# A change to a kernel

A Trainium2 kernel in Tile. Each change is traced through the code before it is run; then its result is given, and at the end why.

## The inputs

From the reference program:

~~~python
D_MODEL = 1024
BATCH = 1
SEQ = 256
DEPTH = 1
CHUNK = 64
N_META = 16
HEAD_DIM = 64
Q_BLOCK = 128
POOL_WINDOWS = (2, 4, 8, 16)
N_POOL_GROUPS = 4
POOL_WIDTH = D_MODEL // 4
POOL_GROUP = POOL_WIDTH // N_POOL_GROUPS
FOX_HEADS = (3 * D_MODEL // 8) // HEAD_DIM
FOX_WIDTH = FOX_HEADS * HEAD_DIM
SB_HEADS = (3 * D_MODEL // 8) // HEAD_DIM
SB_WIDTH = SB_HEADS * HEAD_DIM
MIX_WIDTH = POOL_WIDTH + FOX_WIDTH + SB_WIDTH
IN_WIDTH = POOL_WIDTH + 3 * FOX_WIDTH + FOX_HEADS + 3 * SB_WIDTH
IN_SPLITS = (
    POOL_WIDTH,
    POOL_WIDTH + FOX_WIDTH,
    POOL_WIDTH + 2 * FOX_WIDTH,
    POOL_WIDTH + 3 * FOX_WIDTH,
    POOL_WIDTH + 3 * FOX_WIDTH + FOX_HEADS,
    POOL_WIDTH + 3 * FOX_WIDTH + FOX_HEADS + SB_WIDTH,
    POOL_WIDTH + 3 * FOX_WIDTH + FOX_HEADS + 2 * SB_WIDTH,
)
D_FF = ((8 * D_MODEL // 3 + 255) // 256) * 256
EPS = 1e-6
D_MIX = D_MODEL
D_RWKV = D_MIX // 2
D_NSA = D_MIX - D_RWKV
RWKV_HEADS = D_RWKV // HEAD_DIM
NSA_KV_HEADS = 2
def setup_inputs(seed=0):
    out = dict(first_inputs(seed))
    for name, value in second_inputs(seed + 1).items():
        if name != "x":
            out[name + "_2"] = value
    return out
def setup_inputs(seed=0):
    import zlib
    import numpy as np
    out = dict(_drawn_inputs(seed))
    spreads = {}
    factors = {'norm1_g_2': 3.236,
     'rwkv_k_k_2': 46.632,
     'rwkv_k_a_2': 4.785,
     'rwkv_lnx_w_2': 55.032,
     'rwkv_lnx_b_2': 200.0,
     'nsa_pe_k_2': 92.756,
     'nsa_pe_v_2': 24.672,
     'norm2_g_2': 13.166,
     'norm_f_g_2': 22.39}
    for name, (base, spread) in spreads.items():
        noise = np.random.default_rng([zlib.crc32(name.encode()), seed]).standard_normal(out[name].shape)
        drawn = base * np.exp(spread * noise) if base else spread * noise
        out[name] = __import__('jax').numpy.asarray(drawn.astype(out[name].dtype))
    for name, factor in factors.items():
        out[name] = (out[name] * factor).astype(out[name].dtype)
    return out
~~~

## The kernel

This version passes the check below. Parts that the changes do not touch are left out, as marked.

~~~python
import bisect
import numpy as np
import concourse.bass as bass
import concourse.tile as tile
from concourse import mybir
F32 = mybir.dt.float32
F32R = mybir.dt.float32r
BF16 = mybir.dt.bfloat16
AF = mybir.ActivationFunctionType
OP = mybir.AluOpType
AX = mybir.AxisListType
PSUM = bass.MemoryType.PSUM
P = 128
D = 1024
KD = D // P
T = 256
NM = 16
TT = T + NM
DFF = 2816
KF = DFF // P
EPS = 1e-6
NEG = -float(2.0 ** 100)
VEC = {}
# ... lines 24 to 36 left out
def _cst_layout():
    off = 0
# ... lines 39 to 45 stand in the diff
    return off
NCST = _cst_layout()
CSB = {"ident": 0, "maskkq": 128, "maskqk": 256, "alibi": 384, "slope": 640}
NCSB = 640 + 8 * 128
LEVELS = (16, 32)
HEADS2 = [(g, p) for p in range(4) for g in range(2)]
def _constants():
    c = np.zeros((P, NCST), np.float32)
    def put(name, a):
        o, n = CST[name]
        c[:a.shape[0], o:o + n] = a
    i = np.arange(P)
# ... lines 58 to 63 stand in the diff
    lt = (i[:, None] < i[None, :]).astype(np.float32)
    le = (i[:, None] <= i[None, :]).astype(np.float32)
    put("tri2", np.concatenate([lt, le], 1))
# ... lines 67 to 75 left out
    for q in range(2):
        t = q * P + i
        ok[:, q] = t >= 31
        for x, (g, p) in enumerate(HEADS2):
            for n in range(15):
                e = 16 * n + 31
# ... lines 82 to 99 stand in the diff
    import ml_dtypes
    c = np.zeros((P, NCSB), np.float32)
    i = np.arange(P)
    c[:, 0:P] = np.eye(P)
# ... lines 104 to 106 left out
    rel = P + i[:, None] - k[None, :]
# ... lines 108 to 111 left out
def _colblocks(w, nk, cols):
    k = w.reshape(nk, P, -1)
    out = []
    for c in cols:
        out.append(np.ascontiguousarray(k[:, :, c].transpose(1, 0, 2)).reshape(P, -1))
    return out
def pack(inputs):
# ... lines 119 to 125 left out
    def put(name, arr):
        o, n = VEC[name]
        v[:, o:o + n] = arr.reshape(n, P).T
# ... lines 129 to 134 left out
    o, _ = VEC["invw"]
# ... lines 136 to 142 left out
    w_in = a["w_in"][0]
    u0, qf, kf, vf, fl, qs, ks, vs = 0, 256, 640, 1024, 1408, 1414, 1798, 2182
    ar = np.arange(P)
    order = []
    for p in range(3):
        order += [qs + P * p, ks + P * p, vs + P * p]
    for p in range(3):
# ... lines 150 to 156 stand in the diff
        s = 64 * (g % 2)
        pb[s:s + 64, g // 2, s:s + 64] = pw[g]
    r["poolw"] = pb.reshape(P, 2 * P)
    wo = a["w_out"][0].reshape(KD, P, D)
# ... lines 161 to 164 left out
    def ffn(tag, wg, wu, wd):
        gu = np.stack([wg.reshape(KD, P, KF, P), wu.reshape(KD, P, KF, P)], 0)
# ... lines 167 to 187 left out
    r["w_in2"] = np.stack(_colblocks(w2, KD, tile_cols))
# ... lines 189 to 193 left out
    def cw1(w):
# ... lines 195 to 213 left out
NOW = "now"
SLACK = 0.5
LAG = {"PE": 0.2, "ACT": 0.27, "DVE": 0.26, "POOL": 0.21, "DMA": 1.95}
class Weaver:
    def __init__(self, alloc, banks):
        self.alloc = alloc
        self.free = {t: [0.0] * n for t, n in banks.items()}
        self.now = 0.0
        self.keys = {}
        self.tasks = []
        self.n = 0
        self.cur = [0, 0, None, None, 0.0]
        self.busy = {e: [] for e in LAG}
        self.done = {}
        self.used = {}
# ... lines 229 to 234 stand in the diff
        if n.startswith("xt"):
            f, m = ap.offset // TT, ap.shape[1] if len(ap.shape) == 3 else 1
        elif n.startswith(("raw0_", "hi0_", "lo0_")):
            f, m = ap.offset // 256, max(1, ap.shape[1] // 256)
# ... lines 239 to 249 left out
    def on(self, *aps):
        return ("t", self.avail("PE", aps))
# ... lines 252 to 284 left out
    def op(self, eng, outs, ins, cost, floor=0.0):
        fin = self.place(eng, max(floor, self.floor, self.avail(eng, ins), self.reads(eng, outs)), cost)
# ... lines 287 to 291 left out
        self.cur[4] = max(self.cur[4], fin + LAG[eng])
# ... lines 293 to 295 left out
        self.now = self.start + cost
# ... lines 297 to 299 left out
    def spawn(self, gen, prio):
        self.n += 1
        self.tasks.append([prio, self.n, gen, ("t", self.now), 0.0])
    def signal(self, key, last=False):
        self.keys[key] = max(self.now, self.cur[4]) if last else self.now
# ... lines 305 to 310 stand in the diff
        b = self.alloc(tag)
        self.tag[b.tensor.name] = tag
        return b
    def rel(self, b):
        n = b.tensor.name
        self.free[self.tag[n]].append(self.used[n][0] + 0.25)
    def ready(self, t):
        st = t[3]
# ... lines 319 to 350 left out
class Engine:
    def __init__(self, W, eng, name):
        self.W, self.eng, self.name = W, eng, name
# ... lines 354 to 374 left out
    def __getattr__(self, op):
        f = getattr(self.eng, op)
        def call(*a, **kw):
            W = self.W
            aps = [x for x in list(a) + list(kw.values()) if hasattr(x, "tensor")]
            if op == "dma_start":
# ... lines 381 to 383 left out
                fin = W.place("DMA", max(W.floor, W.avail("DMA", aps[1:]), W.reads("DMA", aps[:1])) + 1.4, b / 360e3)
# ... lines 385 to 400 left out
def build(tc, A, out, dbg=None):
    nc = tc.nc
    pools = []
    def pool(name, **kw):
        cm = tc.tile_pool(name=name, bufs=1, **kw)
        pools.append(cm)
        return cm.__enter__()
    cst = pool("cst")
    wp = pool("wp")
# ... lines 410 to 416 stand in the diff
        n = 1
        for d in shape[1:]:
            n *= d
        tag = "t" if n <= 64 else "s" if n <= TT else "b"
        return sl.tile(shape, dt, name=f"{tag}_{uid[0]}", tag=tag, bufs=NSLOT[tag])
    def alloc(tag):
        uid[0] += 1
# ... lines 424 to 430 stand in the diff
    lastid = [0]
    def mark(n):
        W.cat = n
    def note(cat, r):
        if dbg is not None and "_marks" in dbg:
            dbg["_marks"].append((int(r.ins.name[2:]), cat))
    def mm(o, lhsT, rhs, start, stop):
        n = 1
# ... lines 439 to 446 stand in the diff
        W.pe(o, (i,), 0.109)
        W.emit(lambda: nc.tensor.transpose(o, i, idn))
# ... lines 449 to 454 left out
    def act(o, i, func, floor=0.0, **kw):
        scalar.floor = ph["t"] if func in TABLE else floor
        scalar.activation(o, i, func, **kw)
        if func in TABLE:
            ph["last"] = max(ph["last"], W.start + 0.01)
    stt = vector.scalar_tensor_tensor
    tt = vector.tensor_tensor
    tsc = vector.tensor_scalar
    ptt = gpsimd.tensor_tensor
    xt = cst.tile([P, KD, TT], F32, name="xt")
# ... lines 465 to 471 stand in the diff
    ones = cst.tile([P, P], F32, name="ones")
    mone = cst.tile([P, P], F32, name="mone")
    selm = cst.tile([P, 64], F32, name="selm")
    fo = cst.tile([P, TT], F32, name="fo")
# ... lines 476 to 481 left out
    def V(name, i=0, n=1, rows=P):
        o, _ = VEC[name]
        return vec[:rows, o + i:o + i + n]
    def C(name, rows=P):
        o, n = CST[name]
        return ct[:rows, o:o + n]
# ... lines 488 to 494 stand in the diff
    def plan_ffn(t):
# ... lines 496 to 503 stand in the diff
    ptr = {"raw": 0, "split": 0, "use": 0}
    POOLSPLIT = 0
    NRAW, NSPLIT, AHEAD = 4, 4, 7
    def raw_load(i):
        name, j, n = plan[i]
        raw = wp.tile([P, 1024], F32, name=f"raw{i}", tag="raw", bufs=NRAW)
        sync.dma_start(raw[:, :n], A[name][j][:, :n])
# ... lines 511 to 516 stand in the diff
        lo = wp.tile([P, 1024], F32R, name=f"lo{i}", tag="lo", bufs=NSPLIT)
        act(hi[:, :n], raw[:, :n], AF.Copy, floor=W.now)
        tt(lo[:, :m], raw[:, :m], hi[:, :m].bitcast(F32), OP.subtract)
        if m < n:
            ptt(lo[:, m:n], raw[:, m:n], hi[:, m:n].bitcast(F32), OP.subtract)
        blocks[i] = hi, lo
    def prefetch(u):
        while ptr["raw"] < min(len(plan), u + AHEAD):
            raw_load(ptr["raw"])
            ptr["raw"] += 1
# ... lines 527 to 536 stand in the diff
        act(hi, src, AF.Copy)
        tt(lo, src, hi.bitcast(F32), OP.subtract)
    def scaled(hi, lo, src, g):
        act(hi, src, AF.Copy, scale=g)
        stt(lo, src, g, hi.bitcast(F32), OP.mult, OP.subtract)
    def mm3(o, wh, wl, xh, xl, start, stop):
        mm(o, wh, xl, start, False)
        mm(o, wh, xh, False, False)
        mm(o, wl, xh, False, stop)
    def rsqrt(o, p, scale, eps):
        t = slot([P, TT])
        r, n = o.shape[0], o.shape[-1]
        act(t[:r, :n], p, AF.Ln, bias=V(eps, rows=r), scale=scale)
        act(o, t[:r, :n], AF.Exp, scale=-0.5)
    class Norm:
# ... lines 552 to 554 left out
        def add(self, h, scale=1.0):
            sq = slot([P, TT])[:, :self.N]
            act(sq, h, AF.Square, scale=scale)
            if self.acc is not None:
                n = slot([P, TT])[:, :self.N]
                tt(n, self.acc, sq, OP.add)
                sq = n
            self.acc = sq
    def pairs(n=TT):
        return [slot([P, n], F32R) for _ in range(KD)], [slot([P, n], F32R) for _ in range(KD)]
# ... lines 565 to 570 stand in the diff
        mark("dense " + src)
        for i in range(KD):
            c = i * P
            mm3(b[:, :N], hi[:, c:c + P], lo[:, c:c + P], xh[i][:, n0:n0 + N], xl[i][:, n0:n0 + N], i == 0, i == KD - 1)
# ... lines 575 to 589 stand in the diff
    ah, al = pairs()
    nrm1 = Norm(TT)
    raw = wp.tile([P, 1024], F32, name="raw0", tag="raw", bufs=NRAW)
    hi0 = wp.tile([P, 1024], F32R, name="hi0", tag="hi", bufs=NSPLIT)
    lo0 = wp.tile([P, 1024], F32R, name="lo0", tag="lo", bufs=NSPLIT)
# ... lines 595 to 616 left out
    for _ in range(14):
        mm(warm[:, :P], ones, ones, True, True)
    r1 = slot([P, TT])
# ... lines 620 to 634 left out
    def v_task(m, p):
        yield from W.wait((m, "v", p))
# ... lines 637 to 651 left out
    def head_norm(m, p, o, gain, dst):
        sq = slot([P, T])
# ... lines 654 to 666 left out
    def pv_task(m, p, gain, dst):
        yield from W.wait((m, "vn", p), (m, "p", p, 0), (m, "p", p, 1), (m, "p0"))
# ... lines 669 to 684 left out
    def sb_t0():
        z0 = yield from W.bank("x")
        kbd = []
        for p in range(3):
            yield from W.wait(("sb", "q", p), ("sb", "k", p))
# ... lines 690 to 698 left out
        yield from W.wait(*[("sb", "tot", p, h) for p in range(3) for h in range(2)])
# ... lines 700 to 709 left out
    def sb_head(p, h):
        yield from W.wait(("sb", "q", p), ("sb", "k", p))
        z = yield from W.bank("x")
        mark("mix1")
        qT, kT = st1["sb", "q", p], st1["sb", "k", p]
# ... lines 715 to 728 left out
        mm(z[:, 0:256], C("negtri"), sp[:, 0:256], False, False)
        mm(z[:, P:256], mone, sp[:, 256:384], False, False)
        mm(z[:, 256:384], C("negtri"), sp[:, 256:384], False, True)
        a = slot([P, 384])
        act(a, z[:, :384], AF.Exp)
# ... lines 734 to 747 stand in the diff
        act(fe[:6], fe[:6], AF.Exp, scale=-1.0)
        act(fe[:6], fe[:6], AF.Ln, bias=1.0)
        stt(fz[:6], fz[:6], 0.0, fe[:6], OP.min, OP.subtract)
        cc = slot([P, TT])
# ... lines 752 to 759 stand in the diff
        yield from W.wait(("fx", "q", p), ("fx", "k", p), "c")
        z = yield from W.bank("x")
        mark("mix1")
# ... lines 763 to 777 stand in the diff
        for t, (c0, n) in enumerate(spans):
            vector.tensor_reduce(st[:, t:t + 1], z[:, c0:c0 + n], AX.X, OP.max, negate=True)
        for t, (c0, n) in enumerate(spans):
            act(e[:, c0:c0 + n], z[:, c0:c0 + n], AF.Exp, bias=st[:, t:t + 1], accum_out=st[:, 2 + t:3 + t])
# ... lines 782 to 799 left out
    def fox_t0():
        yield from W.wait(*[("fx", "p0t", i) for i in range(6)])
# ... lines 802 to 810 left out
    def pool_task(j):
        yield from W.wait(("u", j))
# ... lines 813 to 837 left out
    def out_proj(src, j, k0, nk, nf, mh, ml, after=None):
        hi, lo = None, None
        for fo_ in range(nf):
            f = nf * j + fo_
            b = yield from W.bank("mm", "x")
            if hi is None:
                hi, lo = take(src, j if src != "w_out2" else j + (4 if k0 else 0))
# ... lines 845 to 853 left out
    def rstd_task(nrm, key, r, lat, then=None):
# ... lines 855 to 863 left out
    def ffn(t, bh, bl, r, key, after):
        gh, gl = [], []
        keep = {}
        def gate_evac(b):
# ... lines 868 to 873 left out
        def up_evac(b):
            u = slot([P, T])
            tt(u, b, keep["g"], OP.mult)
            H = slot([P, 2, T], F32R)
# ... lines 878 to 897 stand in the diff
    r2 = slot([P, T])
    rf = slot([P, T])
    rc = slot([P, T])
    omu = cst.tile([P, 14], F32, name="omu")
    gg = cst.tile([P, KD], F32, name="gg")
    rccol = cst.tile([P, 2], F32, name="rccol")
    da = slot([P, T])
    dg = slot([P, T])
    rw = [K() for _ in range(4)]
# ... lines 907 to 934 left out
    def shift_evac(o, idx):
        def ev(b):
            pp = slot([P, TT])
            gpsimd.memset(pp[:, 0:1], 0.0)
            tt(pp[:, 1:T + 1], b, rc, OP.mult)
            d = slot([P, T])
            act(d, pp[:, 0:T], AF.Copy, scale=V("mu", idx))
            stt(o, pp[:, 1:T + 1], omu[:, idx:idx + 1], d, OP.mult, OP.add)
            W.signal(("p", idx), True)
        return ev
# ... lines 945 to 950 left out
    def lora_task(p):
        c = rw[p]
        yield from W.wait(("p", 12), "tab_sig")
# ... lines 954 to 957 left out
        yield from W.wait("tanh")
        b = yield from W.bank("x")
        b2 = yield from W.bank("x")
# ... lines 961 to 971 left out
    def dg_task():
        yield from W.wait(("p", 13), "tab_sig")
        act(dg, dg, AF.Sigmoid)
        sig_done()
    def knorm_task(p):
        c = rw[p]
        yield from W.wait(("p", 4 + p))
        c.nrm = slot([P, T])
        act(c.nrm, c.k, AF.Square, scale=V("kk", p))
# ... lines 981 to 986 left out
        yield from W.wait("tab_exp")
# ... lines 988 to 990 left out
    def prep_task(p):
        c = rw[p]
        yield from W.wait(("lora", p), ("kn", p), "tab_exp")
        cs = slot([P, T])
        vector.tensor_tensor_scan(cs, C("scanm"), c.sw, 0.0, OP.mult, OP.add)
# ... lines 996 to 1016 left out
    def matx_task(p):
        c = rw[p]
        yield from W.wait(("a", p))
# ... lines 1020 to 1034 left out
    def prep2_task(p):
        c = rw[p]
        yield from W.wait(("a", p), ("p", p))
# ... lines 1038 to 1051 left out
        yield from W.wait(("p", 8 + p))
# ... lines 1053 to 1066 left out
    inv = {}
    def mats_task(p):
        c = rw[p]
        yield from W.wait(("ar", p))
        ys = []
# ... lines 1072 to 1090 left out
        yield from W.wait(("vn", p))
# ... lines 1092 to 1104 left out
    def inv_task():
        yield from W.wait(*[("x", p) for p in range(4)])
# ... lines 1107 to 1117 left out
        for n, zz in (("n", t), ("t", w)):
            d = tc.dram_tile([P, 256], F32, name=f"inv{n}")
            sync.dma_start(bass.AP(tensor=d.tensor, offset=d.offset, ap=[[256, 8], [2048, 16], [1, 256]]), zz.rearrange("p a b -> p (a b)"))
            o = slot([P, 16, 16])
            sync.dma_start(o, bass.AP(tensor=d.tensor, offset=d.offset, ap=[[16, P], [2048, 16], [1, 16]]))
            inv[n] = o
# ... lines 1124 to 1159 stand in the diff
                b = yield from W.bank("x")
                mark("rwkvtri")
                for h in range(2):
                    transpose(b[:, h * P:h * P + P], Tt[:, h], ident)
# ... lines 1164 to 1167 left out
        c.Tt[q] = Tt
        W.signal(("tri", p, q))
    def solve_task(p):
# ... lines 1171 to 1173 left out
        for q in range(2):
            yield from W.wait(("tri", p, q), ("fy", p, q), ("vn", p))
            Tt, fy = c.Tt[q], c.fy[q]
            b = yield from W.bank("x")
            mark("rwkvsolve")
            if q:
                mm(b[:, 0:P], c.ar[:, q, 0], s1, True, False)
                F = slot([P, P])
                tt(F, b[:, 0:P], fy[:, 0:P], OP.add)
                yield
                mark("rwkvsolve")
            else:
                F = fy
# ... lines 1187 to 1193 stand in the diff
                mm(b[64:P, T + 64 * h:T + 64 * h + 64], c.xa[h][0:64, q, 64:P], Uq[0:64, s], q == 0 and h == 0, True)
            F2 = slot([P, P])
            tt(F2[64:P], b[64:P, T:T + P], F[64:P, 0:P], OP.add)
            yield
# ... lines 1198 to 1204 stand in the diff
            if q == 0:
                b = yield from W.bank("x")
                mark("rwkvsolve")
                mm(b[:, :P], c.vn[:, 1, 1], c.vn[:, 0, 0], True, False)
                mm(b[:, :P], c.vn[:, 1, 0], Uq, False, True)
# ... lines 1210 to 1218 left out
        ys = slot([P, T])
        for q in range(2):
            tt(ys[:, q * P:q * P + P], y[:, q * P:q * P + P], c.fy[q][:, P:T], OP.add)
        W.rel(y)
# ... lines 1223 to 1243 stand in the diff
        split(ys, mh2[4 + p], ml2[4 + p])
        W.signal(("mix2", 4 + p), True)
    st2 = {}
    qT = [slot([P, T]) for _ in range(4)]
    kk2 = slot([P, 2, T])
    mh2, ml2 = mix_tiles()
    def cmp_evac(j):
        def ev(b):
            z = slot([P, 3, P])
            zd = slot([P, 2, P])
            tt(zd, b.rearrange("p (t r) -> p r t", r=2), rc.rearrange("p (t r) -> p r t", r=2), OP.mult)
            sync.dma_start(z[:, 2], A["pe"][j])
            gpsimd.tensor_copy(z[0:64, 0], zd[0:64, 0])
            gpsimd.tensor_copy(z[64:P, 1], zd[64:P, 1])
            sync.dma_start(z[64:P, 0], zd[0:64, 1])
            sync.dma_start(z[0:64, 1], zd[64:P, 0])
# ... lines 1260 to 1294 stand in the diff
        W.rel(b)
        act(h, x, AF.Square)
        tsc(h, h, 0.044715, 1.0, OP.mult, OP.add)
        ptt(h, h, x, OP.mult)
        gpsimd.tensor_scalar(h, h, -27.0, None, OP.max)
        yield
        act(h, h, AF.Exp, scale=-2.0 * float(np.sqrt(np.float32(2.0 / np.pi))))
        act(h, h, AF.Ln, bias=1.0)
        act(h, h, AF.Exp, scale=-1.0)
        ptt(h, h, x, OP.mult)
        yield
        b = yield from W.bank("x")
        mark("nsacmp")
        if j == 0:
            for half in range(2):
                mm(b[:, :32], cw2[:, half * P:half * P + P], h[:, half, 0:32], half == 0, half == 1)
            kcb = slot([P, 32])
            tt(kcb, b[:, :32], C("pairsel"), OP.mult)
            st2["kcb"] = kcb
        else:
            for half in range(2):
                mm(b[:, :64], h[:, half], cw2[:, 256 + half * 64:320 + half * 64], half == 0, half == 1)
            vcb = slot([P, 8, 64])
            tt(vcb, b[:, :64].unsqueeze(1).broadcast_to([P, 8, 64]), C("vmask").unsqueeze(2).broadcast_to([P, 8, 64]), OP.mult)
            st2["vcb"] = vcb
        W.rel(b)
        W.signal(("cmp", j), True)
    def cmp_scores():
        yield from W.wait(("cmp", 0), "gate", *[("q2", p) for p in range(4)])
        b = yield from W.bank("x")
        mark("nsacmp")
        gate = st2["gate"]
# ... lines 1327 to 1330 left out
        st = slot([P, 3, 16])
# ... lines 1332 to 1352 left out
    def nsa_b():
        gate, vn2 = [], []
        wb = []
        bs = []
        for q in range(2):
            bs.append((yield from W.bank("mm")))
        for blk in range(4):
            hi, lo = take("w_b2", blk)
            mark("dense b2")
            for q in range(2):
                for i2 in range(2):
                    i = 2 * blk + i2
                    c0 = i2 * 280
                    xs = slice(q * P, q * P + P)
                    o = bs[q][:, :280]
# ... lines 1368 to 1374 stand in the diff
            tsc(v, b[:, 0:256], rccol[:, q:q + 1], None, OP.mult)
            g = slot([P, 3, 8])
            tsc(g, b[:, 256:280].rearrange("p (a b) -> p a b", b=8), rccol[:, q:q + 1], -80.0, OP.mult, OP.max)
            W.rel(b)
            act(g, g, AF.Exp, scale=-1.0)
            gpsimd.tensor_scalar(g, g, 1.0, None, OP.add)
            vector.reciprocal(g, g)
            vn2.append(v)
            gate.append(g)
        st2["gate"], st2["vn"] = gate, vn2
# ... lines 1385 to 1391 stand in the diff
        sl_h = csb[:, 640 + x * P:640 + x * P + P]
# ... lines 1393 to 1399 stand in the diff
        e = slot([P, 2, n])
        for br in range(2):
            act(e[:, br], zz[:, br], AF.Exp, bias=st[:, br:br + 1], accum_out=st[:, 2 + br:3 + br])
# ... lines 1403 to 1410 left out
        mark("nsa")
        for br in range(2):
            for kt in range(q + 1):
                o = (br * (q + 1) + kt) * P
# ... lines 1415 to 1424 stand in the diff
    def nsa_out(p):
        yield from W.wait("pct", ("cmp", 1), *[("pt", p, g, q) for g in range(2) for q in range(2)])
        o = yield from W.bank("x")
        mark("nsa")
        mm(o[:, :T], st2["vcb"][:, 2 * p:2 * p + 2].rearrange("p a b -> p (a b)"), st2["pct"], True, False)
        for q in range(2):
            for br in range(2):
# ... lines 1432 to 1439 stand in the diff
        W.signal(("mix2", p), True)
    xh2, xl2 = pairs(T)
    def main():
        tiles = [("sb", n, p) for p in range(3) for n in "qkv"]
        tiles += [("fx", n, p) for p in range(2) for n in "qkv"] + [("u", 0), ("u", 1)] + [("fx", n, 2) for n in "qkv"]
        for j, key in enumerate(tiles):
# ... lines 1446 to 1449 left out
            def ev(b, o=o, isq=isq, key=key):
                if isq:
                    stt(o[:, :T], b, 0.125, r1[:, NM:], OP.mult, OP.mult)
                    st1[key] = o[:, :T]
                else:
                    tt(o, b, r1, OP.mult)
                W.signal(key, True)
            yield from dense("w_in", j, ah, al, n0, TT - n0, ev, "r1", ("mm", "x") if j < 4 else ("mm",))
            if j == 3:
# ... lines 1459 to 1475 stand in the diff
        yield from W.wait(*[("mix", i) for i in range(3, 8)])
        bh, bl = pairs(T)
# ... lines 1478 to 1503 left out
        for p in range(4):
# ... lines 1505 to 1507 left out
            W.spawn(mats_task(p), 2)
        W.spawn(inv_task(), 2)
        for p in range(4):
            for q in range(2):
# ... lines 1512 to 1552 stand in the diff
        ch, cl = pairs(T)
        nr2 = Norm(T)
        def after2(f):
            scaled(ch[f], cl[f], hres[f], V("m2", f))
# ... lines 1557 to 1566 left out
        hm = [slot([P, 2, T]) for _ in range(4)]
# ... lines 1568 to 1571 left out
        r5 = slot([P, T])
        b = yield from W.bank("x")
        mark("norm")
        mm(b[:, :T], ones, nr3.acc, True, False)
# ... lines 1576 to 1585 stand in the diff
        W.spawn(v_task("sb", p), 0)
        for h in range(2):
            W.spawn(sb_head(p, h), 0)
        W.spawn(pv_task("sb", p, V("sgain", p), p), 0)
# ... lines 1590 to 1614 left out
~~~

## The check

Each version is built for the chip and then run in the instruction-level simulator with its race detector on. The run must end, and the outputs must be finite and agree with the reference within bounds. A version can fail by a data race, a semaphore race, a deadlock, NaN or inf, wrong values, a read of memory that it has not written, or a refusal by the build. The simulator fills memory that was never written with NaN and refuses most reads of bytes that still belong to an earlier tile. Tile gives a tile its slot at its first write; tiles of one tag take their slots in the order in which the code first writes them, while other ready work may be reordered; a deadlock over slots is found when the kernel is built.

## Change 1, to the kernel above

~~~diff
--- before.py
+++ after.py
@@ -39,7 +39,7 @@
     for name, n in (
         ("ident", 128), ("negtri", 128), ("bd64", 128), ("bdtri16", 96),
         ("pairsel", 32), ("oneh", 6), ("tri2", 256), ("mlev", 256), ("eye16", 256), ("bm16", 8),
-        ("scanm", 256), ("biasc", 256), ("anyok", 2), ("sel", 128), ("vmask", 8),
+        ("scanm", 256), ("biasc", 256), ("anyok", 2), ("sel", 128), ("vmask", 8), ("cen64", 128),
     ):
         CST[name] = (off, n)
         off += n
@@ -58,6 +58,7 @@
     put("ident", np.eye(P, dtype=np.float32))
     put("negtri", -(i[:, None] >= i[None, :]).astype(np.float32))
     put("bd64", (i[:, None] // 64 == i[None, :] // 64).astype(np.float32))
+    put("cen64", np.eye(P, dtype=np.float32) - (i[:, None] // 64 == i[None, :] // 64).astype(np.float32) / 64)
     j = np.arange(96)
     put("bdtri16", -((j[:, None] // 16 == j[None, :] // 16) & (j[:, None] >= j[None, :])).astype(np.float32))
     put("pairsel", (i[:, None] // 64 == np.arange(32)[None, :] // 16).astype(np.float32))
@@ -82,18 +83,17 @@
                 bc[:, q, x, n] = np.where(e <= t, -(2.0 ** -(4 * g + p + 1)) * np.abs(t - e), -1e30)
     put("biasc", bc.reshape(P, 256))
     put("anyok", ok)
-    sel = np.zeros((95, 4, 2, 16), np.float32)
-    for hl in range(2):
+    sel = np.zeros((P, 4, 2, 16), np.float32)
+    for k in range(2):
         for g in range(2):
             for n in range(15):
-                sel[48 * hl + 16 * g + n, :, g, n] = 1
-        sel[48 * hl + 32, :, :, :15] = 1
-    put("sel", sel.reshape(95, P))
+                sel[64 * k + 16 * g + n, :, g, n] = 1
+        sel[64 * k + 32, :, :, :15] = 1
+    put("sel", sel.reshape(P, P))
     put("vmask", (i[:, None] // 16 == np.arange(8)[None, :]).astype(np.float32))
     oh = np.zeros((P, 6), np.float32)
     for h in range(6):
-        oh[h, h] = 1
-        oh[32 + h, h] = 1
+        oh[h::32, h] = 1
     put("oneh", oh)
     return c
 def _constants_bf16():
@@ -150,7 +150,9 @@
         order += [qf + P * p, kf + P * p, vf + P * p]
     order = order[:15] + [u0, u0 + P] + order[15:]
     r["w_in"] = np.stack(_colblocks(w_in, KD, [o + ar for o in order]))
-    r["w_fl"] = _colblocks(w_in, KD, [fl + np.arange(6)])[0]
+    wf = np.zeros((P, KD, 32), f)
+    wf[:, :, :6] = _colblocks(w_in, KD, [fl + np.arange(6)])[0].reshape(P, KD, 6)
+    r["w_fl"] = wf.reshape(P, KD * 32)
     pw = a["pool_w"][0]
     pb = np.zeros((P, 2, P), f)
     for g in range(4):
@@ -229,6 +231,7 @@
         self.tag = {}
         self.queue = []
         self.floor = 0.0
+        self.extra = False
         self.cat = ""
     def keys_of(self, ap):
         n = ap.tensor.name
@@ -305,6 +308,8 @@
     def wait(self, *keys):
         yield ("k", keys)
     def bank(self, *tags):
+        if self.extra and tags == ("x",):
+            tags = ("x", "mm")
         yield ("b", tags)
         f, tag = min((min(self.free[t]), t) for t in tags if self.free[t])
         self.free[tag].remove(f)
@@ -410,7 +415,7 @@
     sl = pool("sl")
     ps = pool("ps", space=PSUM)
     uid = [0]
-    NSLOT = {"s": 68, "b": 26, "t": 24}
+    NSLOT = {"s": 70, "b": 28, "t": 18}
     NBANK = {"mm": 2, "x": 6}
     def slot(shape, dt=F32):
         uid[0] += 1
@@ -424,7 +429,7 @@
         return ps.tile([P, 512], F32, name=f"ps_{tag}_{uid[0]}", tag=tag, bufs=NBANK[tag])
     W = Weaver(alloc, NBANK)
     scalar, vector, gpsimd = Engine(W, nc.scalar, "ACT"), Engine(W, nc.vector, "DVE"), Engine(W, nc.gpsimd, "POOL")
-    sync = Engine(W, nc.sync, "DMA")
+    sync, scal = Engine(W, nc.sync, "DMA"), Engine(W, nc.scalar, "DMA")
     def dump(name, ap):
         if dbg is not None and name in dbg:
             sync.dma_start(dbg[name], ap)
@@ -439,8 +444,8 @@
         for d in rhs.shape[1:]:
             n *= d
         c = {F32: max(0.214, n * 4 / 2400), BF16: max(0.03, n / 2400)}.get(rhs.dtype, max(0.107, n / 2400))
-        if o.shape[0] <= 64 and rhs.dtype == F32:
-            c *= {64: 0.6, 32: 0.35}.get(o.shape[0], 1)
+        if o.shape[0] <= 64:
+            c *= {64: 0.6, 33: 0.6, 32: 0.4}.get(o.shape[0], 1)
         W.pe(o, (lhsT, rhs), c + 0.002)
         W.emit(lambda: nc.tensor.matmul(o, lhsT=lhsT, rhs=rhs, start=start, stop=stop, skip_group_check=True))
     def transpose(o, i, idn):
@@ -465,7 +470,7 @@
     vec = cst.tile([P, NVEC], F32, name="vec")
     ct = cst.tile([P, NCST], F32, name="ct")
     csb = cst.tile([P, NCSB], BF16, name="csb")
-    flw = cst.tile([P, KD * 6], F32, name="flw")
+    flw = slot([P, KD * 32])
     poolw = slot([P, 2 * P])
     lora = [slot([P, 512]) for _ in range(2)]
     cw2 = slot([P, 384])
@@ -488,7 +493,7 @@
     ident = C("ident")
     bd64 = C("bd64")
     identb, maskkq, maskqk = csb[:, 0:P], csb[:, P:2 * P], csb[:, 2 * P:3 * P]
-    ORDER2 = list(range(16)) + [20, 21, 16, 17, 18, 19]
+    ORDER2 = [*range(6), 14, 15, 20, 21, 16, 17, 18, 19, *range(6, 10), 22, 23, 10, 24, 11, 25, 12, 26, 13]
     plan = []
     plan += [("w_in", i, 1024) for i in range(20)]
     plan += [("w_oa", i, 768) for i in range(4)] + [("w_ob", i, 640) for i in range(8)]
@@ -496,8 +501,13 @@
         r = [("gu" + t, i, 1024) for i in range(2 * KF)]
         return r + [("dn" + t, i, 1024 if i % 3 < 2 else 768) for i in range(3 * KD)]
     plan += plan_ffn("1")
-    plan += [("w_in2", i, 1024) for i in ORDER2] + [("w_b2", i, 560) for i in range(4)]
-    plan += [("cw1", i, 1024) for i in range(8)]
+    for j in ORDER2:
+        if j < 22:
+            plan.append(("w_in2", j, 1024))
+        elif j == 22:
+            plan += [("w_b2", i, 560) for i in range(4)]
+        else:
+            plan += [("cw1", 4 * i + j - 23, 1024) for i in range(2)]
     plan += [("w_out2", i, 1024) for i in range(8)]
     plan += plan_ffn("2")
     blocks = {}
@@ -511,6 +521,8 @@
         blocks[i] = raw
     def split_block(i):
         n = plan[i][2]
+        if plan[i][0] == "cw1":
+            return
         m = n if not POOLSPLIT or plan[i][0] not in ("w_in2", "w_b2", "cw1", "w_out2") else POOLSPLIT * n // 16
         raw = blocks[i]
         hi = wp.tile([P, 1024], F32R, name=f"hi{i}", tag="hi", bufs=NSPLIT)
@@ -527,10 +539,11 @@
         while ptr["split"] < min(len(plan), u + NSPLIT):
             split_block(ptr["split"])
             ptr["split"] += 1
-    def take(name, j):
+    def take(name, j, ahead=True):
         u = ptr["use"]
         assert plan[u][:2] == (name, j), (plan[u], name, j)
-        prefetch(u)
+        if ahead:
+            prefetch(u)
         ptr["use"] += 1
         return blocks.pop(u)
     def split(src, hi, lo):
@@ -565,6 +578,16 @@
     def mix_tiles():
         m = [slot([P, 2, T], F32R) for _ in range(KD)]
         return [t[:, 0] for t in m], [t[:, 1] for t in m]
+    def evacuate(b, N, evac, key):
+        def fin():
+            yield from W.wait(*([key] if key else []))
+            evac(b[:, :N])
+            W.rel(b)
+        if key is None or key in W.keys and W.keys[key] <= W.now:
+            evac(b[:, :N])
+            W.rel(b)
+        else:
+            W.spawn(fin(), -1)
     def dense(src, j, xh, xl, n0, N, evac, key=None, tags=("mm",)):
         b = yield from W.bank(*tags)
         hi, lo = take(src, j)
@@ -575,15 +598,26 @@
             if i % 2 == 1 and i < KD - 1:
                 yield NOW
                 mark("dense " + src)
-        def fin():
-            yield from W.wait(*([key] if key else []))
-            evac(b[:, :N])
-            W.rel(b)
-        if key is None or key in W.keys and W.keys[key] <= W.now:
-            evac(b[:, :N])
-            W.rel(b)
-        else:
-            W.spawn(fin(), -1)
+        evacuate(b, N, evac, key)
+    def dense_pair(src, j, xh, xl, N, evacs, key):
+        bs, ws = [], []
+        for i in range(2):
+            bs.append((yield from W.bank("mm", "x")))
+            ws.append(take(src, j + i, i == 0))
+        mark("dense " + src)
+        for ks in (range(KD - 1), (KD - 1,)):
+            for b, (hi, lo), evac in zip(bs, ws, evacs):
+                for i in ks:
+                    c = i * P
+                    mm3(b[:, :N], hi[:, c:c + P], lo[:, c:c + P], xh[i], xl[i], i == 0, i == KD - 1)
+                    if i in (1, 3):
+                        yield NOW
+                        mark("dense " + src)
+                if len(ks) == 1:
+                    evacuate(b, N, evac, key)
+                else:
+                    yield NOW
+                mark("dense " + src)
     hs = [slice(0, 64), slice(64, 128)]
     xv = A["xt"].rearrange("p (k t) -> p k t", t=TT)
     table("natural_log_exp_and_others")
@@ -734,14 +768,16 @@
         st1["sb", "p", p, h] = a
         W.rel(z)
         W.signal(("sb", "p", p, h), True)
-    flh = cst.tile([P, KD * 6], F32R, name="flh")
-    fll = cst.tile([P, KD * 6], F32R, name="fll")
-    ohr = cst.tile([P, 6], F32R, name="ohr")
     cq = slot([P, TT], F32R)
-    ck = slot([P, TT], F32R)
-    def fgate(b):
+    ck = slot([P, TT])
+    def fgate(part):
+        b = yield from W.bank("x")
+        yield W.on(part)
+        mark("dense fl")
+        mm(b[:6, :TT], C("oneh"), part, True, True)
         fz = slot([P, TT])
-        tt(fz[:6], b, r1[:6], OP.mult)
+        tt(fz[:6], b[:6, :TT], r1[:6], OP.mult)
+        W.rel(b)
         tsc(fz[:6], fz[:6], V("fbias", rows=6), None, OP.add)
         fe = slot([P, TT])
         act(fe[:6], fz[:6], AF.Abs)
@@ -752,8 +788,8 @@
         vector.tensor_tensor_scan(cc[:6], fo[:6], fz[:6], 0.0, OP.mult, OP.add)
         vector.tensor_copy(cq[:6], cc[:6])
         tt(cq[32:38], cc[:6], cq[:6].bitcast(F32), OP.subtract)
-        tsc(ck[:6], cq[:6].bitcast(F32), -1.0, None, OP.mult)
-        tsc(ck[32:38], cq[32:38].bitcast(F32), -1.0, None, OP.mult)
+        tsc(ck[64:70], cq[:6].bitcast(F32), -1.0, None, OP.mult)
+        tsc(ck[96:102], cq[32:38].bitcast(F32), -1.0, None, OP.mult)
         W.signal("c", True)
     p0t = slot([P, 2, 96])
     def fox_head(p, h):
@@ -763,15 +799,15 @@
         qT, kT = st1["fx", "q", p], st1["fx", "k", p]
         hd = 2 * p + h
         s = slice(64 * h, 64 * h + 64)
-        oh = ohr[:, hd:hd + 1]
+        cb = slot([P, TT], F32R)
+        tsc(cb, ck, C("oneh")[:, hd:hd + 1], None, OP.mult)
         n1 = NM + P
         spans = ((0, n1), (n1, TT))
         for t, (c0, n) in enumerate(spans):
             zz = z[:, c0:c0 + n]
             qs = slice(t * P, t * P + P)
             mm(zz, qT[s, qs], kT[s, 0:n], t == 0, False)
-            mm(zz, cq[:, NM + t * P:NM + t * P + P], oh.broadcast_to([P, n]), False, False)
-            mm(zz, oh.broadcast_to([P, P]), ck[:, 0:n], False, False)
+            mm(zz, cq[:, NM + t * P:NM + t * P + P], cb[:, 0:n], False, False)
             mm(z[:, c0 + n - P:c0 + n], identb, maskqk, False, t == 1)
         st = slot([P, 8])
         e = slot([P, 416])
@@ -878,20 +914,22 @@
             gh.append(H[:, 0])
             gl.append(H[:, 1])
             split(u, gh[-1], gl[-1])
-        for f in range(KF):
+        yield from dense_pair("gu" + t, 0, bh, bl, T, (gate_evac, up_evac), key)
+        for f in range(1, KF):
             yield from dense("gu" + t, 2 * f, bh, bl, 0, T, gate_evac, key, ("mm", "x"))
             yield from dense("gu" + t, 2 * f + 1, bh, bl, 0, T, up_evac, key, ("mm", "x"))
         table("natural_log_exp_and_others")
         for f in range(KD):
             b = yield from W.bank("mm", "x")
             for kb in range(3):
+                if kb:
+                    yield NOW
                 hi, lo = take("dn" + t, 3 * f + kb)
                 mark("dense dn")
                 for i in range(min(8, KF - 8 * kb)):
                     kk = 8 * kb + i
                     c = i * P
                     mm3(b[:, :T], hi[:, c:c + P], lo[:, c:c + P], gh[kk], gl[kk], kk == 0, kk == KF - 1)
-                yield NOW
             tt(hres[f], b[:, :T], hres[f], OP.add)
             W.rel(b)
             after(f)
@@ -1124,36 +1162,37 @@
         W.signal("inv", True)
     def half(x, li, odd):
         return x.rearrange("p (i s c) -> p i s c", s=2, c=LEVELS[li])[:, :, odd]
+    def halves(x, li, odd):
+        return x.rearrange("p h (i s c) -> p h i s c", s=2, c=LEVELS[li])[:, :, :, odd]
     TRIPAR = 3
     def tri_task(p, q):
         c = rw[p]
         i = 2 * p + q
         yield from W.wait("inv", *([("tri", (i - TRIPAR) // 2, (i - TRIPAR) % 2)] if i >= TRIPAR else []))
         u = 4 * p + 2 * q
-        bm = C("bm16").unsqueeze(2).broadcast_to([P, 8, 16])
+        m = [P, 2, 8, 16]
         Tn, Tt = slot([P, 2, P]), slot([P, 2, P])
         for o, n in ((Tn, "n"), (Tt, "t")):
-            for h in range(2):
-                tt(o[:, h].rearrange("p (a b) -> p a b", b=16), inv[n][:, u + h].unsqueeze(1).broadcast_to([P, 8, 16]), bm, OP.mult)
+            tt(o.rearrange("p h (a b) -> p h a b", b=16), inv[n][:, u:u + 2].unsqueeze(2).broadcast_to(m),
+               C("bm16").unsqueeze(1).unsqueeze(3).broadcast_to(m), OP.mult)
         M = [slot([P, 2, P]) for _ in range(2)]
         for li in range(2):
-            for h in range(2):
-                gpsimd.memset(half(M[li][:, h], li, 1), 0.0)
+            gpsimd.memset(halves(M[li], li, 1), 0.0)
         yield
         for li in range(2):
             b = yield from W.bank("x")
             mark("rwkvtri")
             for h in range(2):
                 mm(b[:, h * 64:h * 64 + 64], c.xa[h][:, q], half(Tn[:, h], li, 0), h == 0, True)
-            for h in range(2):
-                tt(half(M[li][:, h], li, 0), b[:, h * 64:h * 64 + 64].rearrange("p (i c) -> p i c", c=LEVELS[li]), half(C("mlev")[:, li * P:li * P + P], li, 0), OP.mult)
+            lv = [P, 2, 64 // LEVELS[li], LEVELS[li]]
+            tt(halves(M[li], li, 0), b[:, :P].rearrange("p (h i c) -> p h i c", h=2, c=LEVELS[li]),
+               half(C("mlev")[:, li * P:li * P + P], li, 0).unsqueeze(1).broadcast_to(lv), OP.mult)
             yield
             mark("rwkvtri")
             for h in range(2):
                 mm(b[:, P + h * 64:P + h * 64 + 64], M[li][:, h], half(Tt[:, h], li, 1), False, True)
-            for h in range(2):
-                z = half(Tt[:, h], li, 1)
-                tt(z, b[:, P + h * 64:P + h * 64 + 64].rearrange("p (i c) -> p i c", c=LEVELS[li]), z, OP.add)
+            z = halves(Tt, li, 1)
+            tt(z, b[:, P:2 * P].rearrange("p (h i c) -> p h i c", h=2, c=LEVELS[li]), z, OP.add)
             W.rel(b)
             yield
             if li == 0:
@@ -1187,7 +1226,7 @@
             for h, s in enumerate(hs):
                 mm(b[0:64, P + 64 * h:P + 64 * h + 64], Tt[0:64, h, 0:64], F[0:64, s], q == 0 and h == 0, True)
             Uq = slot([P, P])
-            vector.tensor_copy(Uq[0:64], b[0:64, P:2 * P])
+            act(Uq[0:64], b[0:64, P:2 * P], AF.Copy)
             yield
             mark("rwkvsolve")
             for h, s in enumerate(hs):
@@ -1198,7 +1237,7 @@
             mark("rwkvsolve")
             for h, s in enumerate(hs):
                 mm(b[64:P, P + 64 * h:P + 64 * h + 64], Tt[64:P, h, 64:P], F2[64:P, s], False, True)
-            vector.tensor_copy(Uq[64:P], b[64:P, P:2 * P])
+            act(Uq[64:P], b[64:P, P:2 * P], AF.Copy)
             W.rel(b)
             us.append(Uq)
             yield
@@ -1223,21 +1262,18 @@
         b = yield from W.bank("x")
         yield
         mark("rwkvout")
-        mm(b[:, :T], bd64, ys, True, True)
-        stt(ys, b[:, :T], -1.0 / 64, ys, OP.mult, OP.add)
-        W.rel(b)
+        mm(b[:, :T], C("cen64"), ys, True, True)
         sq = slot([P, T])
-        act(sq, ys, AF.Square)
-        b = yield from W.bank("x")
+        act(sq, b[:, :T], AF.Square)
         b2 = yield from W.bank("x")
         yield
         mark("rwkvout")
         mm(b2[:, :T], lora[1][:, p * P:p * P + P], dg, True, True)
-        mm(b[:, :T], bd64, sq, True, True)
+        mm(b2[:, T:], bd64, sq, False, True)
         rs = slot([P, T])
-        rsqrt(rs, b[:, :T], 1.0 / 64, "gneps")
-        W.rel(b)
-        stt(ys, ys, V("lnw", p), rs, OP.mult, OP.mult)
+        rsqrt(rs, b2[:, T:], 1.0 / 64, "gneps")
+        stt(ys, b[:, :T], V("lnw", p), rs, OP.mult, OP.mult)
+        W.rel(b)
         stt(ys, ys, V("lnb", p), c.bv, OP.add, OP.add)
         tt(ys, b2[:, :T], ys, OP.mult)
         W.rel(b2)
@@ -1260,35 +1296,34 @@
             st2["z", j] = z
             W.signal(("z", j), True)
         return ev
-    def cmp_split(j):
-        yield from W.wait(("z", j))
-        zs = sl.tile([P, 2, 3, P], F32R, name=f"zs{j}", tag="zs", bufs=2)
-        split(st2["z", j], zs[:, 0], zs[:, 1])
-        st2["zs", j] = zs.rearrange("p l g (n j) -> p (l g n) j", j=8)
-        W.signal(("zs", j), True)
-    def cmp_dense(j):
-        yield from W.wait(("zs", j))
-        b = yield from W.bank("x")
-        zv = st2["zs", j]
-        for blk in range(4):
-            hi, lo = take("cw1", 4 * j + blk)
-            mark("dense cmp")
-            for i in range(4):
-                jj = 4 * blk + i
-                L = zv[:, jj // 8:jj // 8 + 95, jj % 8]
-                mm(b[:95, :256], L, hi[:, i * 256:i * 256 + 256], jj == 0, False)
-                mm(b[:95, :256], L, lo[:, i * 256:i * 256 + 256], False, jj == 15)
+    def cmp_dense(blk):
+        yield from W.wait(("z", 0), ("z", 1))
+        if blk == 0:
+            st2["cmpb"] = yield from W.bank("x")
+        b = st2["cmpb"]
+        zv = [st2["z", j].rearrange("p g (n j) -> p (g n) j", j=8) for j in range(2)]
+        w = [take("cw1", 4 * j + blk) for j in range(2)]
+        mark("dense cmp")
+        for i in range(4):
+            jj = 4 * blk + i
+            for j in range(2):
+                mm(b[64 * j:64 * j + 33, :256], zv[j][:, jj // 8:jj // 8 + 33, jj % 8], w[j][:, i * 256:i * 256 + 256], jj == 0, jj == 15)
+        if blk < 3:
             yield NOW
-        W.spawn(cmp_hidden(j, b), 1)
-    def cmp_hidden(j, b):
+            return
         pre = slot([P, 256])
-        act(pre[:95], b[:95, :256], AF.Copy)
-        W.rel(b)
+        for j in range(2):
+            act(pre[64 * j:64 * j + 33], b[64 * j:64 * j + 33, :256], AF.Copy)
+        W.rel(b)
+        for j in range(2):
+            W.spawn(cmp_hidden(j, pre), 1)
+    def cmp_hidden(j, pre):
+        r = slice(64 * j, 64 * j + 33)
         b = yield from W.bank("x")
         yield
         mark("nsacmp")
         for half in range(2):
-            mm(b[:, half * P:half * P + P], pre[:95, half * P:half * P + P], C("sel", 95), half == 0, True)
+            mm(b[:, half * P:half * P + P], pre[r, half * P:half * P + P], C("sel")[r], half == 0, True)
         h = slot([P, 2, P])
         x = slot([P, 2, P])
         act(x, b[:, :256], AF.Copy)
@@ -1368,7 +1403,8 @@
                     mm(o, xl2[i][:, xs], hi[:, c0:c0 + 280], i == 0, False)
                     mm(o, xh2[i][:, xs], hi[:, c0:c0 + 280], False, False)
                     mm(o, xh2[i][:, xs], lo[:, c0:c0 + 280], False, i == KD - 1)
-            yield NOW
+            if blk < 3:
+                yield NOW
         for q in range(2):
             b = bs[q]
             v = slot([P, 2, P])
@@ -1385,7 +1421,7 @@
         W.signal("gate", True)
     al_b = csb[:, 384:640]
     def probs_task(p, g, q):
-        yield from W.wait(("q2", p), "kk2", "gate", "tab_exp")
+        yield from W.wait(("qs", p), "kk", "gate", "tab_exp")
         x = 2 * p + g
         s = slice(64 * g, 64 * g + 64)
         n = P * (q + 1)
@@ -1393,7 +1429,9 @@
         z = yield from W.bank("x")
         mark("nsa")
         zz = z[:, :2 * n].rearrange("p (b k) -> p b k", b=2)
-        mm(zz, qT[p][s, q * P:q * P + P], kk2[s, :, 0:n], True, False)
+        qs = st2["q", p][g][:, q * P:q * P + P]
+        mm(zz, qs, st2["k"][g][:, :, 0:n], True, False)
+        mm(zz, qs[s], st2["kl"][s, :, 0:n], False, False)
         mm(zz, sl_h, al_b[:, T - n:].unsqueeze(1).broadcast_to([P, 2, n]), False, True)
         st = slot([P, 8])
         vector.tensor_reduce(st[:, 0:2], zz, AX.X, OP.max, negate=True)
@@ -1415,10 +1453,7 @@
                 transpose(b[:, o:o + P], e[:, br, kt * P:kt * P + P], ident)
         pt = slot([P, 2, q + 1, P])
         pf = pt.rearrange("p a b c -> p (a b c)")
-        if q:
-            act(pf, b, AF.Copy)
-        else:
-            vector.tensor_copy(pf, b[:, :T])
+        act(pf, b[:, :2 * n], AF.Copy)
         W.rel(b)
         st2["p", p, g, q] = pt
         W.signal(("pt", p, g, q), True)
@@ -1432,8 +1467,9 @@
                 for kt in range(q + 1):
                     for g, s in enumerate(hs):
                         mm(o[s, q * P:q * P + P], st2["vn"][kt][:, br, s], st2["p", p, g, q][:, br, kt], False, br == 1 and kt == q)
-            yield NOW
-            mark("nsa")
+            if q == 0:
+                yield NOW
+                mark("nsa")
         act(mh2[p], o[:, :T], AF.Copy)
         tt(ml2[p], o[:, :T], mh2[p].bitcast(F32), OP.subtract)
         W.rel(o)
@@ -1459,17 +1495,21 @@
                 sync.dma_start(flw, A["w_fl"])
                 sync.dma_start(poolw, A["poolw"])
             if j == 6:
-                split(flw, flh, fll)
-                gpsimd.tensor_copy(ohr, C("oneh"))
-                gpsimd.memset(cq.bitcast(F32), 0.0)
-                gpsimd.memset(ck.bitcast(F32), 0.0)
+                gpsimd.memset(cq[:64].bitcast(F32), 0.0)
+                gpsimd.memset(cq[64:].bitcast(F32), 1.0)
+                gpsimd.memset(ck[:64], 1.0)
+                gpsimd.memset(ck[64:], 0.0)
             if j == 8:
                 b = yield from W.bank("mm")
                 mark("dense fl")
-                for i in range(KD):
-                    mm3(b[:6, :TT], flh[:, 6 * i:6 * i + 6], fll[:, 6 * i:6 * i + 6], ah[i], al[i], i == 0, i == KD - 1)
-                fgate(b[:6, :TT])
+                for n, x in enumerate((al, ah)):
+                    for i in range(KD):
+                        c = 32 * (i % 4)
+                        mm(b[c:c + 32, :TT], flw[:, 32 * i:32 * i + 32], x[i].bitcast(F32), n == 0 and i < 4, n == 1 and i >= 4)
+                part = slot([P, TT])
+                act(part, b[:, :TT], AF.Copy)
                 W.rel(b)
+                W.spawn(fgate(part), 0)
         yield from W.wait(*[("mix", i) for i in range(3)])
         for j in range(4):
             yield from out_proj("w_oa", j, 0, 3, 2, mh, ml)
@@ -1512,41 +1552,61 @@
                 W.spawn(tri_task(p, q), 3)
         for p in range(4):
             W.spawn(solve_task(p), 3)
-        for j in range(2):
-            W.spawn(cmp_split(j), 3)
         W.spawn(cmp_scores(), 1)
         for p in range(4):
             for g in range(2):
                 for q in range(2):
                     W.spawn(probs_task(p, g, q), 4)
             W.spawn(nsa_out(p), 4)
-        order = [(da, 12), (dg, 13)] + [(rw[p].k, 4 + p) for p in range(4)]
-        for p in range(4):
-            order += [(rw[p].r, p), (rw[p].v, 8 + p)]
-        j = 0
-        for o, idx in order:
-            yield from dense("w_in2", j, xh2, xl2, 0, T, shift_evac(o, idx), "rc", ("mm", "x") if idx in (12, 13) else ("mm",))
-            j += 1
-        for i in range(2):
-            yield from dense("w_in2", j, xh2, xl2, 0, T, cmp_evac(i), "rc")
-            j += 1
-        for i in range(2):
-            def evk(b, i=i):
-                tt(kk2[:, i], b, rc, OP.mult)
-                if i == 1:
-                    W.signal("kk2", True)
-            yield from dense("w_in2", 20 + i, xh2, xl2, 0, T, evk, "rc")
-        for p in range(4):
-            def evq(b, p=p):
-                stt(qT[p], b, 0.125, rc, OP.mult, OP.mult)
-                W.signal(("q2", p), True)
-            yield from dense("w_in2", 16 + p, xh2, xl2, 0, T, evq, "rc")
-        W.cur[0] = 3.5
-        yield from nsa_b()
-        for i in range(2):
-            yield from cmp_dense(i)
+        def evac2(j):
+            if j < 6:
+                return shift_evac(*((da, 12), (dg, 13), *[(rw[p].k, 4 + p) for p in range(4)])[j])
+            if j < 14:
+                p = (j - 6) // 2
+                return shift_evac(rw[p].v, 8 + p) if j % 2 else shift_evac(rw[p].r, p)
+            if j < 16:
+                return cmp_evac(j - 14)
+            def ev(b):
+                if j < 20:
+                    q = qT[j - 16]
+                    stt(q, b, 0.125, rc, OP.mult, OP.mult)
+                    W.signal(("q2", j - 16), True)
+                    st, lo = [slot([P, T], F32R) for _ in range(2)], slot([P, T], F32R)
+                    for g in range(2):
+                        act(st[g], q, AF.Copy)
+                    tt(lo, q, st[0].bitcast(F32), OP.subtract)
+                    for g in range(2):
+                        sync.dma_start(st[g][hs[1 - g]].bitcast(F32), lo[hs[g]].bitcast(F32))
+                    st2["q", j - 16] = st
+                    W.signal(("qs", j - 16), True)
+                else:
+                    tt(kk2[:, j - 20], b, rc, OP.mult)
+                    if j == 20:
+                        return
+                    hi = slot([P, 2, T], F32R)
+                    st2["kl"] = slot([P, 2, T], F32R)
+                    split(kk2, hi, st2["kl"])
+                    st2["k"] = [slot([P, 2, T], F32R) for _ in range(2)]
+                    for g in range(2):
+                        for s in hs:
+                            sync.dma_start(st2["k"][g][s].bitcast(F32), hi[hs[g]].bitcast(F32))
+                    W.signal("kk", True)
+            return ev
+        yield from dense_pair("w_in2", 0, xh2, xl2, T, (evac2(0), evac2(1)), "rc")
+        for j in ORDER2[2:]:
+            if j < 22:
+                W.cur[0] = 9
+                yield from dense("w_in2", j, xh2, xl2, 0, T, evac2(j), "rc")
+            elif j == 22:
+                W.cur[0] = 3.5
+                yield from nsa_b()
+            else:
+                W.cur[0] = 9
+                yield from cmp_dense(j - 23)
         W.cur[0] = 9
+        W.extra = True
         yield from W.wait(*[("mix2", i) for i in range(4)])
+        W.extra = False
         for j in range(4):
             yield from out_proj("w_out2", j, 0, 4, 2, mh2, ml2)
         yield from W.wait(*[("mix2", 4 + i) for i in range(4)])
@@ -1576,10 +1636,10 @@
         yield W.on(last.acc)
         mm(b[:, :T], ones, last.acc, False, True)
         rsqrt(r5, b[:, :T], 1.0, "eps")
-        for i in (3, 0, 1, 2):
-            (gpsimd.tensor_tensor if i == 3 else tt)(hm[i], hm[i], r5.unsqueeze(1).broadcast_to([P, 2, T]), OP.mult)
-        for i in (0, 1, 3, 2):
-            sync.dma_start(out[:, 2 * i:2 * i + 2], hm[i])
+        for eng, queue, i, j, n in ((ptt, scal, 3, 0, 2), (tt, sync, 0, 0, 1), (tt, sync, 0, 1, 1), (tt, sync, 1, 0, 2), (tt, sync, 2, 0, 2)):
+            y = hm[i][:, j:j + n]
+            eng(y, y, r5.unsqueeze(1).broadcast_to([P, n, T]), OP.mult)
+            queue.dma_start(out[:, 2 * i + j:2 * i + j + n], y)
     W.spawn(norm1_task(), 0)
     W.spawn(sb_t0(), 0)
     for p in range(3):
~~~

### Trace

1. Hunks in order.
- `CST`/`_constants`: adds `cen64`; `sel` becomes 128 rows in blocks at 0 and 64; `oneh` gets ones at `h::32`.
- `pack`: `w_fl` padded to 32 columns per k.
- `Weaver.extra`: "x" requests may take "mm" banks.
- `NSLOT` s 68→70, b 26→28, t 24→18; new DMA queue `scal`; cost model.
- `flw` moves to a slot; `ORDER2` and `plan` reordered; `cw1` not split; `take(..., ahead)`.
- `evacuate`, `dense_pair` added; used in `ffn` and layer 2.
- `fgate`, `cq`/`ck`/`cb` in `fox_head`.
- `tri_task` merges per-head operations; `Uq` copies move to ScalarE; group norm with `cen64`.
- `cmp_dense`/`cmp_hidden` in fp32, 33-row tiles; `zs` tag removed.
- `probs_task` uses hi/lo stacks built by DMA; yields trimmed.
- Main: memsets, the `fl` matmuls, `evac2`, final scaling and stores.

2. Space. An "s" slot is 272×4 = 1088 B, so +2176. A "t" slot is 192 B, so −1152. A "b" slot is at least 2048 B, so +4096 or more. `cen64` adds 512. Removed: `flw`, `flh`, `fll` (192 each), `ohr`, and `zs` at 2×3072 = 6144. With 2048 B slots the net is about −1.1 KB. Some "b" tiles are in lines left out, so the total cannot be formed.

3. `fl` matmuls. `c = 32*(i%4)`; for n=0, i=0..3 start in quadrants 0..3; i=4..7 and all n=1 accumulate. Does one start clear another group's bits? The Trainium skill, "PSUM — Partial Sum Buffer", says the clear covers only the quadrants written, so the four groups are independent. `part` row `32c+h` holds a partial sum; `oneh[h::32,h]` adds the four. Rows 6..31 are products of zero weights, written and finite. `[P,256]` makes `flw` an "s" tile, DMA-written at j==3, read at j==8. `ah`, `al` are float32r tiles read through a bitcast, as `hi.bitcast(F32)` is read; the values are unchanged.

4. Fox bias. After the memsets and `fgate`: `cq` has rows 0:6 = c hi, 32:38 = c lo, rest of 0:64 zero, 64:128 ones. `ck` has rows 0:64 ones, 64:70 = −hi, 96:102 = −lo, rest zero. `cb = ck × oneh[:,hd]` keeps rows hd, 32+hd (1) and 64+hd, 96+hd (−hi_k, −lo_k). `cq.T @ cb` = hi_q + lo_q − hi_k − lo_k, as before. `ck` is now fp32; the values come from `cq`, already rounded, so rounding into `cb` loses nothing. `tsc(ck[64:70], cq[:6]...)` has one tensor input, shifted by whole quadrants, like `cq[32:38]` from `cc[:6]`. Are the memsets before the writes? Memsets at j==6, `fgate` spawned at j==8, `cb` behind `"c"`.

5. `dense_pair` and weight slots. `take(src,j,True)` at use u prefetches splits to u+3, filling four `hi` slots u..u+3. The second take skips prefetch, so split u+4, which needs slot u, is not written before u's matmuls. The next `dense` at u+2 splits up to u+5, after both blocks' matmuls are written. Gate evacuates before up in the `len(ks)==1` pass; if both are deferred, the `fin` tasks wait on one key at priority −1 with gate spawned first, so `keep["g"]` is set there provided ties are broken by spawn number, which is left out.

6. Raw slots with `cw1`. `NRAW` 4, `AHEAD` 7. A raw tile is freed by its split, except `cw1`, freed by matmuls. Plan near there, with B = index of `w_b2` 0: B..B+3 `w_b2`; B+4, B+5 `cw1`; B+6 `w_in2` 10; B+7, B+8 `cw1`; B+9 dense; B+10, B+11; B+12 dense; B+13, B+14; B+15 dense. At use u, splits up to u+3 are written before u's matmuls on ScalarE, but raw loads up to u+6 only wait on the sync queue.
- u = B+3: split of B+6 needs raw B+6; live raws B+4, B+5, B+6: three.
- u = B+4: splits to B+7 (none real). u = B+5: to B+8, none real. Both takes come before the matmuls, which need raws B+4, B+5.
- u = B+6: split B+9 needs raw B+9; B+4, B+5 are freed by matmuls already written; live B+7, B+8, B+9: three.
- u = B+7, B+8: splits to B+11, none real. u = B+9: split B+12; live B+10..B+12.
- u = B+13, B+14: splits to B+17 (`w_out2` 0, 1) are written before the matmuls of B+13, B+14. Live: B+13, B+14 plus two rotating; B+15 was split at u = B+12. Raw B+16 and B+17 fit in the other two slots.
No cycle through the splits. Does a blocked raw load stall a needed sync DMA? The `z`, `st`, `k` copies belong to j = 14..21, placed earlier in `ORDER2`, where raw frees depend only on splits. At u = B−1 the loads reach B+5 only. At u = B+2 load B+8 waits with B+4..B+7 held; B+6 is freed by its split at u = B+3, whose `hi` slot depends on earlier matmuls. Loads B+9, B+10 wait for the `cw1` matmuls, which need only `z`, signalled long before. The inverse DMAs of `inv_task` may queue behind them, but `cmp_dense` does not depend on them, except through an "x" bank.

7. `cmp_dense`. `z` viewed as 48 rows of 8; `jj//8 + 33` ≤ 34 rows, inside. Row 32 with jj<8 reads `pe` columns jj, with jj≥8 row 33, as the old row 32 did. Rows 15 and 31 mix groups but `sel` drops them (n < 15). Outputs 0:33 and 64:97 touch quadrants 0–1 and 2–3: disjoint starts. `pre[r]` and `sel[r]` read only written rows. `cmp_hidden` j = 0 and 1 use row tiles 0 and 64 in separate banks.

8. Group norm. `cen64` is symmetric, `b` = centred `ys`. `b2[:, :T]` starts and clears the whole bank on all 128 partitions, so `b2[:, T:]` without start overwrites. `act(sq, b)` and `stt(ys, b...)` are ordered through `rs`. Each VectorE instruction has at most one PSUM input.

9. `probs_task`. `st[g]` holds q hi in half g, q lo of half g in the other half; `k[g]` holds k hi of half g in both. Product: q_hi·k_hi + q_lo·k_hi; `qs[s]` with `kl[s]` adds q_hi·k_lo. The DMA overwriting `st[0][64:]` follows `tt(lo, q, st[0])` through `lo`. Both DMA sides are bitcast to F32, so no cast is asked of the sync queue. The second matmul has K = 64 (row tile 0 or 64) into the bank that a K = 128 matmul wrote; the earlier code had the same K = 64 then K = 128 sequence into `zz`, and a full-row matmul occupies the rows the tile needs. `b[:, :2*n]`: 256 for q=0, 512 for q=1, matching `pf`.

10. `tri_task`. Operands are `[P,2,8,16]` and `[P,2,i,c]`: three free dims. `b[:, :P]` as (h i c) equals the old `h*64` slices. Final stores cover `out` rows 6–7, 0, 1, 2–3, 4–5: all eight.

11. Slot counts. New "s" tiles: 3×4 for q, `cb`×6, `part`, `flw`; new "b" tiles: `hi`, `kl`, two `k`, against +2. "t" falls by six. Whether the live sets fit depends on lines left out.

12. Weighing. No printed line gives a wrong value, an unwritten read or an unordered access. The open risks are a slot deadlock (steps 6, 11) or a build refusal over space or float32r operands written by DMA; none is certain. The riskiest new access is the unsplit `cw1` raw tile, closed by `take` preceding matmuls that need only `z`, and by at most four live raws. The forecast is a pass, with modest confidence.

Verdict before the run: it passes the check (chance of passing: 62 in 100).

### Result

The version passed the check.

## Why change 1 passed

A near version deadlocked:

~~~text
DeadlockException: Deadlock detected!
Tile hi146_1526 (needed by I-7227, InstActivation from kernel.py::402) is waiting for a slot of tag 'hi' of pool 'wp' (bufs=4); all of that tag's slots are held by hi142_1489, hi143_1498, hi144_1507, hi145_1522.
Tile raw150_1534 (needed by I-7272, InstDMACopy from kernel.py::394) is waiting for a slot of tag 'raw' of pool 'wp' (bufs=4); all of that tag's slots are held by raw146_1497, raw147_1506, raw148_1521, raw149_1525.
If the tiles on a line above must be live at the same time, raise bufs= for their tag or give some of them another tag.
  line 1672, in kernel: with tile.TileContext(nc) as tc:
~~~

From that version to this one:

~~~diff
--- before.py
+++ after.py
@@ -540,8 +540,9 @@
             split_block(ptr["split"])
             ptr["split"] += 1
-    def take(name, j):
+    def take(name, j, ahead=True):
         u = ptr["use"]
         assert plan[u][:2] == (name, j), (plan[u], name, j)
-        prefetch(u)
+        if ahead:
+            prefetch(u)
         ptr["use"] += 1
         return blocks.pop(u)
@@ -603,5 +604,5 @@
         for i in range(2):
             bs.append((yield from W.bank("mm", "x")))
-            ws.append(take(src, j + i))
+            ws.append(take(src, j + i, i == 0))
         mark("dense " + src)
         for ks in (range(KD - 1), (KD - 1,)):
@@ -768,6 +769,4 @@
         W.rel(z)
         W.signal(("sb", "p", p, h), True)
-    flh = slot([P, KD * 32], F32R)
-    fll = slot([P, KD * 32], F32R)
     cq = slot([P, TT], F32R)
     ck = slot([P, TT])
@@ -1497,5 +1496,4 @@
                 sync.dma_start(poolw, A["poolw"])
             if j == 6:
-                split(flw, flh, fll)
                 gpsimd.memset(cq[:64].bitcast(F32), 0.0)
                 gpsimd.memset(cq[64:].bitcast(F32), 1.0)
@@ -1505,8 +1503,8 @@
                 b = yield from W.bank("mm")
                 mark("dense fl")
-                for n, (w, x) in enumerate(((flh, al), (flh, ah), (fll, ah))):
+                for n, x in enumerate((al, ah)):
                     for i in range(KD):
                         c = 32 * (i % 4)
-                        mm(b[c:c + 32, :TT], w[:, 32 * i:32 * i + 32], x[i], n == 0 and i < 4, n == 2 and i >= 4)
+                        mm(b[c:c + 32, :TT], flw[:, 32 * i:32 * i + 32], x[i].bitcast(F32), n == 0 and i < 4, n == 1 and i >= 4)
                 part = slot([P, TT])
                 act(part, b[:, :TT], AF.Copy)
~~~

The tightest place is `dense_pair`, which holds two weight blocks before writing any matmul on either. The deciding rule comes from the code and the message: tag `hi` has `NSPLIT` = 4 slots, and `prefetch(u)` splits up to u+3, so the split of u+3 needs the slot of block u−1, which only that block's matmuls free. `take(src, j + i, i == 0)` with `if ahead: prefetch(u)` keeps this: only the first take prefetches, filling u..u+3.

The near version's `take(src, j + i)` prefetched twice. The plan has 20+4+8+44+24 = 100 blocks, then 22+4+8+8 = 42, so 142 is `gu2` block 0, the pair in the second `ffn`. The take at 143 split up to 146: "hi146_1526 ... waiting for a slot of tag 'hi'", held by hi142..hi145. hi142 is freed only by its matmul on the last `xh`. The cycle likely closes because the blocked ScalarE copy stands ahead of work that matmul needs; the message does not name it and the Weaver's ordering is left out. raw150 follows: raw146 stays unsplit. The other hunks of that diff (`flh`, `fll` and the `fl` matmuls) touch neither tag that the message names. The pairs at 32 and 100 are not named; why is not shown. The build found the deadlock, so no program resulted.

The simulator pass settles nothing about the chip.

The trace in hindsight. Step 5 decided it: the second take skips the split of u+4. Step 12 ranked the `cw1` raws riskiest; the near run points to `dense_pair`.

False: step 6, "live raws B+4, B+5, B+6: three": four, since raw B+7, loaded at u = B+1, takes the last slot; at u = B+6 "three" is likewise four, with B+10; at u = B+9 "live B+10..B+12" omits B+13, loaded at u = B+7. Steps 6 and 12, "need only `z`": they also need the bank `cmpb`.

Steps 2, 5 (tie order) and 11 rested on left-out lines; step 9's row-tile argument was a guess, not run on a chip. The result settles space, slot counts and DMA-written float32r operands for build and simulator.

To carry over. When a change takes two prefetched blocks before using either, recount the tiles of each tag live after the second take against `bufs`. A lookahead equal to `bufs` leaves no spare slot: one more split must wait for the older block's readers, and it can deadlock when it is written before them.
